# Two-layer transformer encoder with three gated attention branches and an MLP

A Trainium2 kernel in Tile, and a series of changes to it. Each change is traced through the code, then its result is given.

The kernel runs two encoder layers over 512 tokens of 1024 features: three attention branches with tanh-formed gates, an output projection, a squared-ReLU MLP and two layer norms. Each fp32 matmul operand is split into an F32R part `hi` and a remainder `lo`, and `mm3` accumulates three of their products in one PSUM bank. `Stream` loads weight tiles from the sync queue in planned order, splits them on the scalar and vector engines, and `take` hands them out first in, first out. `attention` walks 64 slots of branch, head and query block with scores traced two slots ahead, while the generator queues `Work` and `Chores` weave in projections, gates and head preparation. Slot counts per tag and generated semaphores order the engines.

## The inputs

The reference program's inputs, by name, type and shape:

~~~text
x: float32 [1, 512, 1024]
w_in: float32 [2, 1024, 5376]
b_gate: float32 [2, 3072]
q_norm_b: float32 [2, 64]
k_norm_b: float32 [2, 64]
rpb_c: float32 [2, 4, 15, 31]
w_branch_a: float32 [2, 256, 1024]
w_branch_b: float32 [2, 512, 1024]
w_branch_c: float32 [2, 256, 1024]
w_out: float32 [2, 1024, 1024]
ln1_g: float32 [2, 1024]
ln1_b: float32 [2, 1024]
w_up: float32 [2, 1024, 4096]
w_down: float32 [2, 4096, 1024]
ln2_g: float32 [2, 1024]
ln2_b: float32 [2, 1024]
~~~

## The kernel

This version passes the check below.

~~~python
from collections import deque
from contextlib import ExitStack, nullcontext
import numpy as np
import concourse.bass as bass
import concourse.tile as tile
from concourse import mybir
from concourse._compat import with_exitstack
from concourse.masks import make_identity
F32 = mybir.dt.float32
F32R = mybir.dt.float32r
AF = mybir.ActivationFunctionType
ALU = mybir.AluOpType
AX = mybir.AxisListType
P = 128
L = 2
S = 512
D = 1024
FF = 4096
KB = D // P
TB = S // P
HD = 64
GRID_W = 64
ROWS = S // GRID_W
CC = 16
RAWS = 2
NEG = -1e30
ALPHA = (2 * L) ** 0.25
LN_EPS = 1e-5
RMS_EPS = 1e-6
SCALE = HD ** -0.5
A_CONFIGS = ((128, 1), (512, 4), (2048, 16))
C_KEYS = {0: (0, 2), 1: (0, 3), 2: (1, 4), 3: (2, 4)}
C_OFF = {0: 0, 1: 256, 2: 640, 3: 1024}
C_WID = 1280
class Split:
    def __init__(self, hi, lo):
        self.hi, self.lo = hi, lo
    def __getitem__(self, i):
        return Split(self.hi[i], self.lo[i])
    def map(self, f):
        return Split(f(self.hi), f(self.lo))
class Work:
    def __init__(self):
        self.queue = deque()
        self.owed = 0.0
    def add(self, *generators):
        self.queue.extend(generators)
    def step(self):
        try:
            return next(self.queue[0])
        except StopIteration:
            self.queue.popleft()
            return 0
    def pump(self, cost):
        self.owed += cost
        while self.queue and self.owed > 0:
            c = self.step()
            if c is None:
                break
            self.owed -= c
        self.owed = min(self.owed, 0.0)
    def finish(self, generator):
        while generator in self.queue:
            if self.step() is None:
                raise RuntimeError("blocked")
    def flush(self):
        while self.queue:
            if self.step() is None:
                raise RuntimeError("blocked")
class Chores:
    def __init__(self):
        self.queue = []
        self.turn = 0
    def add(self, generator):
        self.queue.append([generator, 0])
    def step(self, waits):
        for c in self.queue:
            if waits and c[1] > self.turn:
                continue
            try:
                n = next(c[0])
            except StopIteration:
                self.queue.remove(c)
                return True
            if n is not None:
                c[1] = self.turn + n
                return True
        return False
    def pump(self):
        self.turn += 1
        self.step(True)
        if len(self.queue) > 2:
            self.step(True)
    def flush(self):
        while self.queue:
            if not self.step(False):
                raise RuntimeError("blocked")
@with_exitstack
def encoder(ctx: ExitStack, tc: tile.TileContext, x, w_qkv, w_c, w_gate, b_gate, qn, kn, rpb,
            w_ba, w_bb, w_bc, w_out, ln1_g, ln1_b, w_up, w_down, ln2_g, ln2_b,
            mask_a, rope_a, rope_b, out):
    nc = tc.nc
    const = ctx.enter_context(tc.tile_pool(name="const", bufs=1))
    wts = ctx.enter_context(tc.tile_pool(name="wts", bufs=1))
    glob = ctx.enter_context(tc.tile_pool(name="glob", bufs=1))
    dram = ctx.enter_context(tc.tile_pool(name="dram", bufs=1, space=bass.MemoryType.DRAM))
    psum = ctx.enter_context(tc.tile_pool(name="psum", bufs=8, space=bass.MemoryType.PSUM))
    def bank(name):
        return psum.tile([P, 512], F32, tag="ps", name=name)
    def f32(ap):
        return ap.bitcast(F32)
    ident = const.tile([P, P], F32, name="ident")
    make_identity(nc, ident)
    nhalf = const.tile([P, 16], F32, name="nhalf")
    nc.vector.memset(nhalf, -0.5)
    def mm3(ps, lhs, rhs, start, stop):
        nc.tensor.matmul(ps, lhs.hi, rhs.hi, start=start, stop=False)
        nc.tensor.matmul(ps, lhs.hi, rhs.lo, start=False, stop=False)
        nc.tensor.matmul(ps, lhs.lo, rhs.hi, start=False, stop=stop)
    extra = [None]
    def cuts(i):
        return [slice(0, 512), slice(512, 1024)] if i < 2 else [slice(None)]
    class Stream:
        def __init__(self):
            self.todo, self.issued, self.ready = deque(), deque(), deque()
            self.used = [0, 0]
            self.turn, self.burst = 0, 1
            self.split_count = self.issue_count = 0
        def plan(self, srcs, more=None):
            more = more or [0] * len(srcs)
            self.todo.extend(zip(srcs, more))
        def split(self):
            raw, more, _ = self.issued.popleft()
            pool, n = (extra[0], 3) if more else (wts, 5)
            self.used[more] += 1
            hi = pool.tile([P, 1024], F32R, tag="whi", name="whi", bufs=n)
            lo = pool.tile([P, 1024], F32R, tag="wlo", name="wlo", bufs=n)
            for s in cuts(self.split_count):
                nc.scalar.activation(hi[:, s], raw[:, s], AF.Copy)
                nc.vector.tensor_tensor(lo[:, s], raw[:, s], f32(hi[:, s]), op=ALU.subtract)
            self.split_count += 1
            w = Split(hi, lo)
            w.more = more
            self.ready.append(w)
        def issue(self):
            while self.todo and len(self.issued) < RAWS:
                src, more = self.todo.popleft()
                raw = wts.tile([P, 1024], F32, tag="raw", name="raw", bufs=RAWS)
                for s in cuts(self.issue_count):
                    nc.sync.dma_start(raw[:, s], src[:, s])
                self.issue_count += 1
                self.issued.append((raw, more, self.turn))
        def advance(self):
            self.turn += 1
            n = self.burst
            while n and self.issued and self.issued[0][2] < self.turn:
                more = self.issued[0][1]
                if self.used[more] == (5, 3)[more]:
                    break
                self.split()
                n -= 1
            self.issue()
        def take(self, k):
            if not self.ready:
                self.issue()
                self.split()
            w = self.ready.popleft()
            self.advance()
            v = w.map(lambda t: t.rearrange("p (k n) -> p k n", k=k))
            v.more = w.more
            return v
        def free(self, w):
            self.used[w.more] -= 1
    stream = Stream()
    def split_psum(dst, ps, scale=None):
        if scale is None:
            nc.scalar.activation(dst.hi, ps, AF.Copy)
            nc.vector.tensor_tensor(dst.lo, ps, f32(dst.hi), op=ALU.subtract)
        else:
            nc.scalar.activation(dst.hi, ps, AF.Copy, scale=scale)
            nc.vector.scalar_tensor_tensor(dst.lo, ps, scale, f32(dst.hi), op0=ALU.mult, op1=ALU.subtract)
    xT = Split(glob.tile([P, TB, KB, P], F32R, name="xTh"), glob.tile([P, TB, KB, P], F32R, name="xTl"))
    def transpose_in(tb, row):
        for g in range(2):
            ps = bank("pst")
            for j in range(4):
                k = 4 * g + j
                nc.tensor.transpose(ps[:, j * P:(j + 1) * P], row[:, k * P:(k + 1) * P], ident)
            split_psum(xT[:, tb, 4 * g:4 * g + 4], ps.rearrange("p (a b) -> p a b", a=4))
    def load_x(pool, src):
        xs = []
        for tb in range(TB):
            t = pool.tile([P, D], F32, tag=f"x{tb}", name="x")
            nc.sync.dma_start(t, src[tb * P:(tb + 1) * P, :])
            xs.append(t)
        return xs
    def add_stats(pool, z, ps, n, scale, st):
        s = slice(n * 512, (n + 1) * 512)
        nc.vector.scalar_tensor_tensor(z[:, s], z[:, s], scale, ps, op0=ALU.mult, op1=ALU.add)
        if st is not None:
            nc.vector.bn_stats(st[:, n], z[:, s])
    def layer_norm(pool, z, st, gb, after=None):
        mv = pool.tile([P, 2], F32, tag="mv", name="mv", bufs=4)
        nc.vector.bn_aggr(mv, st.rearrange("p a b -> p (a b)"))
        ve = pool.tile([P, 2], F32, tag="ve", name="ve", bufs=4)
        nc.vector.tensor_scalar(ve[:, :1], mv[:, 1:2], LN_EPS, None, op0=ALU.add)
        nc.gpsimd.tensor_tensor(ve[:, 1:], ve[:, :1], nhalf[:, :1], op=ALU.pow)
        nc.vector.scalar_tensor_tensor(z, z, mv[:, 0:1], gb[:, 0], op0=ALU.subtract, op1=ALU.mult)
        for s in (slice(0, 512), slice(512, 1024)):
            nc.vector.scalar_tensor_tensor(z[:, s], z[:, s], ve[:, 1:], gb[:, 1, s], op0=ALU.mult, op1=ALU.add)
            if after:
                after(s)
    def stats_tile(pool):
        return pool.tile([P, 2, 6], F32, tag="st", name="st", bufs=4)
    def load_gb(pool, g, b):
        t = pool.tile([P, 2, D], F32, tag="gb", name="gb", bufs=1)
        for i, v in enumerate((g, b)):
            nc.sync.dma_start(t[:, i], bass.AP(tensor=v.tensor, offset=v.offset, ap=[[0, P], [1, D]]))
        return t
    ropea = const.tile([P, 2, TB, 16], F32, name="ropea")
    ropeb = const.tile([P, 2, TB, HD], F32, name="ropeb")
    def by_columns(t):
        return t.rearrange("p (r q c) -> p q r c", r=ROWS, q=TB, c=CC)
    def blocks(t):
        return t.rearrange("p (q r c) -> p q r c", r=ROWS, q=TB, c=CC)
    def as_is(t):
        return t
    def attention(l, keep, qk, open_heads):
        work = Work()
        V, raws = {}, {}
        flags = set()
        chores = Chores()
        def value_tile():
            return pool.tile([P, TB, 2, 2 * HD], F32R, tag="v", name="v", bufs=3)
        def put_value(v, ps):
            split_psum(Split(v[..., :HD], v[..., HD:]), ps)
        def raw_tile(name, n):
            raws[name] = qk.tile([P, TB, n], F32, tag="rw", name="rw", bufs=1)
        def project(n, evac, cost, before=None, order=None):
            per = 1024 // n
            nw = KB // per
            w, ps = [], {}
            order = order or [(tb, i) for tb in range(TB) for i in range(nw)]
            for tb, i in order:
                if before:
                    before(tb, i)
                while len(w) <= i:
                    w.append(stream.take(per))
                if i == 0:
                    ps[tb] = bank("psq")[:, :n]
                for j in range(per):
                    k = i * per + j
                    mm3(ps[tb], xT[:, tb, k], w[i][:, j], k == 0, k == KB - 1)
                    yield cost
                if i == nw - 1:
                    if tb == TB - 1:
                        for c in w:
                            stream.free(c)
                    evac(tb, ps[tb])
        def a_qk(tb, ps):
            if tb == 0:
                raw_tile("a", 512)
            nc.scalar.activation(raws["a"][:, tb], ps, AF.Copy)
            v = raws["a"][:, tb].rearrange("p (h d) -> p h d", d=HD)
            x1 = v[:, :, 0:16]
            t1 = qk.tile([P, 8, 16], F32, tag="ra1", name="ra1", bufs=1)
            t2 = qk.tile([P, 8, 16], F32, tag="ra2", name="ra2", bufs=1)
            cos = ropea[:, 0, tb][:, None, :].to_broadcast([P, 8, 16])
            s0 = ropea[:, 1, tb, 0:8][:, None, :].to_broadcast([P, 8, 8])
            s1 = ropea[:, 1, tb, 8:16][:, None, :].to_broadcast([P, 8, 8])
            nc.vector.tensor_tensor(t1, x1, cos, op=ALU.mult)
            nc.vector.tensor_tensor(t2[:, :, 0:8], v[:, :, 8:16], s0, op=ALU.mult)
            nc.vector.tensor_tensor(t2[:, :, 8:16], v[:, :, 0:8], s1, op=ALU.mult)
            nc.vector.tensor_tensor(x1, t1, t2, op=ALU.add)
        def a_v(tb, ps):
            if tb == 0:
                V["a"] = [value_tile(), value_tile()]
            for i in range(2):
                put_value(V["a"][i][:, tb], ps[:, i * P:(i + 1) * P].rearrange("p (h d) -> p h d", d=HD))
        def b_kv(tb, ps):
            if tb == 0:
                assert "a1" in flags
                raw_tile("b", 640)
                V["b"] = value_tile()
            nc.scalar.activation(raws["b"][:, tb, 512:], ps[:, :P], AF.Copy)
            put_value(V["b"][:, tb], ps[:, P:].rearrange("p (h d) -> p h d", d=HD))
        def b_q(tb, ps):
            nc.scalar.activation(raws["b"][:, tb, :512], ps, AF.Copy)
            chores.add(norm_rotate(tb))
        def norm_rotate(tb):
            raw = raws["b"][:, tb]
            r = raw.rearrange("p (h d) -> p h d", d=HD)
            sq = pool.tile([P, 10, HD], F32, tag="sq", name="sq", bufs=2)
            nc.scalar.activation(sq, r, AF.Square)
            cs = pool.tile([P, 2, 2, HD], F32, tag="cs", name="cs", bufs=1)
            nc.vector.tensor_tensor(cs, gqk, ropeb[:, :, tb][:, None].to_broadcast([P, 2, 2, HD]), op=ALU.mult)
            yield 1
            ss = pool.tile([P, 2, 10], F32, tag="ss", name="ss", bufs=2)
            nc.vector.tensor_reduce(ss[:, 0], sq, axis=AX.X, op=ALU.add)
            nc.vector.tensor_scalar(ss[:, 0], ss[:, 0], 1.0 / HD, RMS_EPS, op0=ALU.mult, op1=ALU.add)
            nc.gpsimd.tensor_tensor(ss[:, 1], ss[:, 0], nhalf[:, :10], op=ALU.pow)
            yield 2
            nc.vector.tensor_tensor(r, r, ss[:, 1][:, :, None].to_broadcast([P, 10, HD]), op=ALU.mult)
            t2 = pool.tile([P, 10, HD], F32, tag="sq", name="t2", bufs=2)
            spans = ((0, 8), (8, 10))
            for i, (h0, h1) in enumerate(spans):
                r4, t4 = (t[:, h0:h1].rearrange("p h (a b d) -> p h a b d", a=2, b=2) for t in (r, t2))
                sin = cs[:, i, 1].rearrange("p (a b d) -> p a b d", a=2, b=2)
                for b in range(2):
                    nc.gpsimd.tensor_tensor(t4[:, :, :, b], r4[:, :, :, 1 - b],
                                            sin[:, None, :, b].to_broadcast([P, h1 - h0, 2, 16]), op=ALU.mult)
            yield 2
            for i, (h0, h1) in enumerate(spans):
                nc.vector.tensor_tensor(r[:, h0:h1], r[:, h0:h1],
                                        cs[:, i, 0][:, None, :].to_broadcast([P, h1 - h0, HD]), op=ALU.mult)
            nc.vector.tensor_tensor(r, r, t2, op=ALU.add)
            if tb == TB - 1:
                flags.add("b")
        def wide(out, name):
            w = stream.take(KB)
            ps = bank(name)
            out.append(ps)
            for k in range(KB):
                mm3(ps, w[:, k], xT[:, :, k], k == 0, k == KB - 1)
                yield 1
            stream.free(w)
        c_rows = {}
        def c_project(m):
            got = []
            yield from wide(got, "psc")
            c_rows[m] = keep.tile([P, S], F32, tag="t", name="ct", bufs=2)
            nc.scalar.activation(blocks(c_rows[m]), by_columns(got[0]), AF.Copy)
        def c_values(m):
            while m == 0 and "a" not in flags:
                yield None
            V["c", m] = value_tile()
            ps = bank("psv")
            for tb in range(TB):
                nc.tensor.transpose(ps[:, tb * P:(tb + 1) * P], c_rows[m][:, tb * P:(tb + 1) * P], ident)
            put_value(V["c", m], ps.rearrange("p (t h d) -> p t h d", t=TB, d=HD))
            yield 0.5
        pairs = {}
        def transposed(raw, col):
            ps = bank("psk")
            for tb in range(TB):
                nc.tensor.transpose(ps[:, tb * P:(tb + 1) * P], raw[:, tb, col:col + P], ident)
            return ps
        def head_k(ps, h, src=as_is, dst=as_is):
            k = Split(pool.tile([P, S], F32R, tag="kh", name="kh", bufs=3),
                      pool.tile([P, S], F32R, tag="kl", name="kl", bufs=3))
            own = slice(h * HD, (h + 1) * HD)
            for i in (h, 1 - h):
                to = slice(i * HD, (i + 1) * HD)
                nc.scalar.activation(dst(k.hi[to]), src(ps[own]), AF.Copy)
                nc.vector.tensor_tensor(dst(k.lo[to]), src(ps[own]), dst(f32(k.hi[own])), op=ALU.subtract)
            return k
        def head_q(ps, h, src=as_is, dst=as_is):
            q = pool.tile([P, S], F32R, tag="qs", name="qs", bufs=3)
            own, other = (slice(i * HD, (i + 1) * HD) for i in (h, 1 - h))
            nc.scalar.activation(dst(q[own]), src(ps[own]), AF.Copy, scale=SCALE)
            cut = [slice(None)] if src is as_is else [(slice(None), i) for i in range(TB)]
            for i in cut:
                nc.vector.scalar_tensor_tensor(dst(q[other])[i], src(ps[own])[i], SCALE, dst(f32(q[own]))[i],
                                               op0=ALU.mult, op1=ALU.subtract)
            return q
        def c_pair(m):
            got = []
            yield from wide(got, "psc")
            yield from wide(got, "psc")
            chores.add(prepare("c", m, *got, (by_columns, blocks)))
            yield 1
        def prepare(name, m, qt, kt, how=()):
            while name == "c" and ("ac", "ca")[m] not in flags:
                yield None
            ks, qs = [], []
            for i in range(2):
                if kt is not None:
                    ks.append(head_k(kt, i, *how))
                    yield 1
            for i in range(2):
                qs.append(head_q(qt, i, *how))
            if name == "b":
                if kt is not None:
                    pairs["kb"] = ks
                ks = [pairs["kb"][m // 2]] * 2
            pairs[name, m] = ks, qs
            yield 1
        def make_pair(name, m):
            kt = None
            if name == "a":
                qt, kt = transposed(raws["a"], m * P), transposed(raws["a"], 256 + m * P)
            else:
                if m == 0:
                    kt = transposed(raws["b"], 512)
                qt = transposed(raws["b"], m * P)
            flags.add(f"{name}{m}")
            return prepare(name, m, qt, kt)
        bias = {}
        def load_bias(h):
            bias[h] = pool.tile([P, C_WID], F32, tag="bias", name="bias", bufs=2)
            nc.sync.dma_start(bias[h], rpb[l, h])
        def keys_of(name, qb):
            return C_KEYS[qb] if name == "c" else (0, TB)
        def scores(name, h, qb):
            ks, qs = pairs[name, h // 2]
            q, k = qs[h % 2], ks[h % 2]
            k0, k1 = keys_of(name, qb)
            n = (k1 - k0) * P
            ps = bank("pss")[:, :n]
            nc.tensor.matmul(ps, q[:, qb * P:(qb + 1) * P], k.hi[:, k0 * P:k1 * P], start=True, stop=False)
            nc.tensor.matmul(ps, q[:, qb * P:(qb + 1) * P], k.lo[:, k0 * P:k1 * P], start=False, stop=True)
            p = pool.tile([P, S], F32, tag="p", name="p", bufs=4)[:, :n]
            st = pool.tile([P, 4], F32, tag="stat", name="stat", bufs=4)
            if name == "b":
                s = ps
                nc.vector.tensor_reduce(st[:, 0:1], ps, axis=AX.X, op=ALU.max)
            else:
                s = p
                add = maska[:, (3 - qb) * P:(3 - qb) * P + S] if name == "a" else bias[h][:, C_OFF[qb]:C_OFF[qb] + n]
                nc.vector.tensor_tensor_reduce(s, ps, add, 1.0, -3e38, ALU.add, ALU.max, st[:, 0:1])
            nc.vector.tensor_scalar(st[:, 1:2], st[:, 0:1], -1.0, None, op0=ALU.mult)
            nc.scalar.activation(p, s, AF.Exp, bias=st[:, 1:2], accum_out=st[:, 2:3])
            def normalize():
                nc.vector.reciprocal(st[:, 3:4], st[:, 2:3])
                (nc.vector if name == "c" else nc.gpsimd).tensor_scalar(p, p, st[:, 3:4], 1.0, op0=ALU.mult, op1=ALU.mult)
            return p, normalize
        pts = {}
        def turn(name, h, qb, p):
            if qb == 0:
                pts["now"] = Split(pool.tile([P, TB, S], F32R, tag="pth", name="pth", bufs=1),
                                   pool.tile([P, TB, S], F32R, tag="ptl", name="ptl", bufs=1))
            pt = pts["now"]
            k0, k1 = keys_of(name, qb)
            n = k1 - k0
            ps = bank("psp")[:, :n * P]
            for j in range(n):
                nc.tensor.transpose(ps[:, j * P:(j + 1) * P], p[:, j * P:(j + 1) * P], ident)
            split_psum(pt[:, k0:k1, qb * P:(qb + 1) * P], ps.rearrange("p (k q) -> p k q", q=P))
        oT = {}
        def values(name, h):
            v = {"a": lambda: V["a"][h // 2][:, :, h % 2], "b": lambda: V["b"][:, :, h // 4],
                 "c": lambda: V["c", h // 2][:, :, h % 2]}[name]()
            pt = pts["now"]
            po = bank("pso")
            order = (1, 2, 0, 3) if name == "c" else range(TB)
            for i, kb in enumerate(order):
                q0, q1 = keys_of(name, kb)
                sl = slice(q0 * P, q1 * P)
                nc.tensor.matmul(po[:, sl], v[:, kb], pt.hi[:, kb, sl], start=i == 0, stop=False, skip_group_check=True)
                nc.tensor.matmul(po[:, sl], v[:, kb], pt.lo[:, kb, sl], start=False, stop=i == TB - 1, skip_group_check=True)
            half = (h % 2) * HD
            if half == 0:
                oT["part"] = pool.tile([P, S], F32, tag="of", name="of", bufs=1)
            of = oT["part"]
            dst, a, b = of[half:half + HD], po[:HD], po[HD:]
            if name == "c":
                dst = by_columns(dst)
                a, b = blocks(a), blocks(b)
            nc.scalar.activation(dst, a, AF.Copy)
            nc.vector.tensor_tensor(dst, dst, b, op=ALU.add)
            if half:
                m = h // 2
                slot = {"a": (0, 1), "c": (2, 3), "b": (4, 0, 1, 2)}[name][m]
                o = Split(keep.tile([P, S], F32R, tag=f"oh{slot}", name="oh", bufs=1),
                          keep.tile([P, S], F32R, tag=f"ol{slot}", name="ol", bufs=1))
                split_psum(o, of)
                oT[name, m] = o
        merged = [None] * KB
        def gate(br, m, out):
            got = []
            yield from wide(got, "psg")
            j = br * KB + m
            nc.scalar.activation(out, got[0], AF.Tanh, bias=hb[:, j:j + 1], scale=0.5)
        def gates_a(ms):
            for m in ms:
                merged[m] = keep.tile([P, S], F32, tag=f"mg{m}", name="mg", bufs=1)
                yield from gate(0, m, merged[m])
        wbr = {}
        def branch(name, m, t):
            nk = 4 if name == "b" else 2
            per = 8 // nk
            if m % per == 0:
                wbr[name] = stream.take(8)
            w = wbr[name]
            ps = bank("psb")
            for k in range(nk):
                mm3(ps, w[:, (m % per) * nk + k], oT[name, k], k == 0, k == nk - 1)
                yield 1
            if m % per == per - 1:
                stream.free(w)
            nc.vector.scalar_tensor_tensor(t, t, 1.0, ps, op0=ALU.add, op1=ALU.mult)
        def branch_a():
            for m in range(KB):
                yield from branch("a", m, merged[m])
        def gated(name, m):
            t = keep.tile([P, S], F32, tag="t", name="t", bufs=2)
            yield from gate({"b": 1, "c": 2}[name], m, t)
            yield from branch(name, m, t)
            nc.gpsimd.tensor_tensor(merged[m], merged[m], t, op=ALU.add)
        def branch_c():
            for m in range(KB):
                yield from gated("c", m)
        g = lambda br, ms: [w_gate[l, br * KB + m] for m in ms]
        stream.plan(g(0, (0, 1)) + [w_qkv[l, i] for i in (10, 11)])
        stream.plan([w_c[l, i] for i in (0, 2, 4, 1, 3)])
        stream.plan([w_qkv[l, i] for i in (6, 7, 8, 9)] + [w_c[l, 5]])
        stream.plan(g(0, range(2, 8)) + [w_ba[l, 0], w_ba[l, 1]])
        for m in range(KB):
            stream.plan(g(2, [m]) + ([w_bc[l, m // 4]] if m % 4 == 0 else []))
        cp = [c_pair(0), c_pair(1)]
        bq = project(512, b_q, 1)
        def before(tb, i):
            if l == 0:
                if i == 0 and tb < 2:
                    late.popleft()()
                if (tb, i) in ((0, 3), (1, 3)):
                    late.popleft()()
            elif i == 0 and tb in (1, 2):
                late.popleft()()
        order = None
        if l == 0:
            order = [(tb, i) for i in range(4) for tb in range(2)] + [(tb, i) for tb in (2, 3) for i in range(4)]
        work.add(project(512, a_qk, 1, before, order))
        with tc.manual_schedule() if l == 0 else nullcontext():
            work.flush()
        pool = open_heads()
        hb = keep.tile([P, 3 * KB], F32, tag="hb", name="hb")
        nc.sync.dma_start(hb, b_gate[l])
        nc.vector.tensor_scalar(hb, hb, 0.5, None, op0=ALU.mult)
        gqk = pool.tile([P, 2, 2, HD], F32, tag="gqk", name="gqk", bufs=1)
        for i, w in enumerate((qn, kn)):
            nc.sync.dma_start(gqk[:, i], bass.AP(tensor=w.tensor, offset=w[l].offset, ap=[[0, P], [HD, 2], [1, HD]]))
        if l == 0:
            nc.sync.dma_start(ropeb, rope_b)
        maska = pool.tile([P, 3 * P + S], F32, tag="bias", name="maska", bufs=2)
        nc.sync.dma_start(maska, mask_a)
        work.add(project(256, a_v, 0.5))
        work.pump(4)
        chores.add(make_pair("a", 0))
        while chores.queue:
            chores.pump()
            work.pump(2)
        work.flush()
        load_bias(0)
        work.add(gates_a((0, 1)), project(256, b_kv, 0.5), cp[0], c_project(0), cp[1], c_values(0), bq,
                 c_project(1), gates_a((2,)), c_values(1), gates_a(range(3, 8)), branch_a(), branch_c())
        slots = [(name, h, qb) for name, n in (("a", 4), ("c", 4), ("b", 8)) for h in range(n) for qb in range(TB)]
        rate = {"a": 2.1, "c": 2.85, "b": 1.6}
        def need(key):
            if key[:2] == ("c", 0) or key[:2] == ("c", 2):
                work.finish(cp[key[1] // 2])
            if key == ("b", 0):
                work.finish(bq)
            if key[1] % 2 == 0 and (key[0], key[1] // 2) not in pairs:
                if key == ("b", 0) and "b0" not in flags:
                    chores.flush()
                    chores.add(make_pair("b", 0))
                chores.flush()
        probs = deque()
        def ahead(i):
            if i < len(slots):
                nxt = slots[i]
                if nxt[2] == 0:
                    need(nxt[:2])
                p, normalize = scores(*nxt)
                probs.append(p)
                if nxt[2] == TB - 1:
                    flags.add(nxt[0] + "abcdefgh"[nxt[1]])
                return normalize
            return lambda: None
        ahead(0)()
        ahead(1)()
        for i, (name, h, qb) in enumerate(slots):
            normalize = ahead(i + 2)
            chores.pump()
            work.pump(rate[name])
            normalize()
            if qb == 0 and i:
                values(*slots[i - 1][:2])
                if (name, h) == ("a", 2):
                    flags.add("a")
            turn(name, h, qb, probs.popleft())
            if name == "a" and h == 1 and qb == 0:
                chores.add(make_pair("a", 1))
            if qb == 2 and (name, h) in (("a", 3), ("c", 0), ("c", 1)):
                load_bias(1 if name == "a" else h + 2)
            if "b" in flags and "cc" in flags and "b0" not in flags:
                chores.add(make_pair("b", 0))
            if name == "b" and h % 2 == 1 and h < 7 and qb == 0:
                chores.add(make_pair("b", h // 2 + 1))
            chores.pump()
            work.pump(rate[name])
        work.flush()
        stream.plan([a for m in range(KB) for a in g(1, [m]) + ([w_bb[l, m // 2]] if m % 2 == 0 else [])])
        def tail():
            steps = 0
            for m in range(KB):
                for _ in gated("b", m):
                    steps += 1
                    if steps == 4:
                        values(*slots[-1][:2])
                yield merged[m]
        return tail
    def token_major(lhs, n_k, half_done, done, between=None):
        ps = [[bank("psd") for _ in range(2)] for _ in range(TB)]
        held = []
        def step(k, w, tb, n):
            mm3(ps[tb][n], lhs[k][:, tb * P:(tb + 1) * P], w[:, n], k == 0, k == n_k - 1)
        for k in range(n_k):
            w = stream.take(2)
            if k < n_k - 4:
                for tb in range(TB):
                    for n in range(2):
                        step(k, w, tb, n)
                stream.free(w)
            else:
                held.append((k, w))
        for tb in range(TB):
            for n in range(2):
                for k, w in held:
                    step(k, w, tb, n)
                half_done(tb, n, ps[tb][n])
                if n == 0 and between:
                    between(tb)
            done(tb)
        for k, w in held:
            stream.free(w)
    late = deque()
    x_dram = x
    right = ExitStack()
    xp = right.enter_context(tc.tile_pool(name="x", bufs=1, side="right", reuse_waits="tile"))
    stream.plan([w_qkv[0, i] for i in range(6)])
    for tb in range(TB):
        t = xp.tile([P, D], F32, tag=f"x{tb}", name="x")
        for i in range(2 if tb == 0 else 1):
            s = slice(i * 512, (i + 1) * 512) if tb == 0 else slice(None)
            nc.sync.dma_start(t[:, s], x[tb * P:(tb + 1) * P, s])
        late.append(lambda tb=tb, t=t: transpose_in(tb, t))
        if tb == 0:
            stream.issue()
    nc.sync.dma_start(ropea, rope_a)
    for l in range(L):
        with ExitStack() as left:
            def pool(stack, name, side="left"):
                return stack.enter_context(tc.tile_pool(name=f"{name}{l}", bufs=1, side=side, reuse_waits="tile"))
            keep = pool(left, "keep")
            with ExitStack() as inner:
                def open_heads():
                    right.close()
                    return pool(inner, "heads")
                tail = attention(l, keep, pool(inner, "qk"), open_heads)()
                sums = [next(tail)]
            xp = pool(right, "x", "right")
            extra[0] = pool(right, "wts", "right")
            stream.plan([w_out[l, k] for k in range(KB)], [0] * 4 + [1] * 3 + [0])
            for half in range(2):
                more = [int(m % 8 in (1, 4, 6)) for m in range(16)]
                stream.plan([w_up[l, half * 16 + m] for m in range(16)], more)
                stream.plan([w_down[l, half * 16 + m] for m in range(16)], more[:12] + [1] * 3 + [0])
            if l < L - 1:
                stream.plan([w_qkv[l + 1, i] for i in range(6)])
            with ExitStack() as inner:
                mix = pool(inner, "mix", "right")
                gb = load_gb(mix, ln1_g[l], ln1_b[l])
                xs = load_x(xp, x_dram)
                mg = []
                for m in range(KB):
                    if m:
                        sums.append(next(tail))
                    t = Split(mix.tile([P, S], F32R, tag=f"mh{m}", name="mh"),
                              mix.tile([P, S], F32R, tag=f"ml{m}", name="ml"))
                    split_psum(t, sums[m], scale=0.5)
                    mg.append(t)
                left.close()
                st = [stats_tile(mix) for _ in range(TB)]
                def half_done(tb, n, ps):
                    add_stats(mix, xs[tb], ps, n, ALPHA, st[tb])
                def done(tb):
                    layer_norm(mix, xs[tb], st[tb], gb)
                    late.append(lambda: transpose_in(tb, xs[tb]))
                def between(tb):
                    if tb > 1:
                        late.popleft()()
                stream.burst = 2
                token_major(mg, KB, half_done, done, between)
                stream.burst = 1
            mlp = pool(left, "mlp")
            gb = load_gb(mlp, ln2_g[l], ln2_b[l])
            if l < L - 1:
                x_dram = dram.tile([S, D], F32, name="x_dram")
            for half in range(2):
                hid = []
                def hidden(m, ps):
                    r = mlp.tile([P, S], F32, tag="r", name="r", bufs=2)
                    nc.scalar.activation(r, ps, AF.Relu)
                    nc.vector.tensor_tensor(r, r, r, op=ALU.mult)
                    t = Split(mlp.tile([P, S], F32R, tag=f"hh{m}", name="hh"),
                              mlp.tile([P, S], F32R, tag=f"hl{m}", name="hl"))
                    split_psum(t, r)
                    hid.append(t)
                for m0 in range(0, 16, 4):
                    cut = [(0, 2), (2, 4)] if half == 0 and m0 == 0 else [(0, 4)]
                    ws, ps = [], []
                    for a, b in cut:
                        for i in range(4):
                            if a == 0:
                                ws.append(stream.take(KB))
                                ps.append(bank("psu"))
                            for k in range(KB):
                                mm3(ps[i][:, a * P:b * P], ws[i][:, k], xT[:, a:b, k], k == 0, k == KB - 1)
                            if b == TB:
                                stream.free(ws[i])
                                hidden(m0 + i, ps[i])
                            elif i in (0, 2):
                                late.popleft()()
                st = [stats_tile(mlp) for _ in range(TB)]
                def half_done(tb, n, ps):
                    add_stats(mlp, xs[tb], ps, n, 1.0 if half else ALPHA, st[tb] if half else None)
                def done(tb):
                    if not half:
                        return
                    z = xs[tb]
                    dst = (out if l == L - 1 else x_dram)[tb * P:(tb + 1) * P, :]
                    layer_norm(mlp, z, st[tb], gb, lambda s: nc.sync.dma_start(dst[:, s], z[:, s]))
                    if l < L - 1:
                        late.append(lambda: transpose_in(tb, z))
                def between(tb):
                    if half and l < L - 1 and tb > 1:
                        late.popleft()()
                stream.burst = 1 + half
                token_major(hid, 16, half_done, done, between)
                stream.burst = 1
    right.close()
def _tables():
    pos = np.arange(S)
    d = np.arange(3 * P + S)[None, :] - 3 * P - np.arange(P)[:, None]
    count = np.zeros(d.shape)
    for window, dil in A_CONFIGS:
        radius = window // (2 * dil)
        count += (d % dil == 0) & (np.abs(d) <= radius * dil)
    mask_a = np.where(count > 0, np.log(np.maximum(count, 1)), NEG).astype(np.float32)
    def angles(p, half, theta):
        inv = np.float32(theta) ** (-np.arange(half, dtype=np.float32) / np.float32(half))
        return (p.astype(np.float32)[:, None] * inv.astype(np.float32)[None, :]).astype(np.float32)
    def table(*angs):
        cos = np.concatenate([np.concatenate([np.cos(a)] * 2, -1) for a in angs], -1)
        sin = np.concatenate([np.concatenate([-np.sin(a), np.sin(a)], -1) for a in angs], -1)
        t = np.stack([cos, sin]).astype(np.float32)
        return np.ascontiguousarray(t.reshape(2, TB, P, -1).transpose(2, 0, 1, 3))
    rope_a = table(angles(pos, 8, 500000.0))
    rope_b = table(angles(pos // GRID_W, 16, 10000.0), angles(pos % GRID_W, 16, 10000.0))
    q = np.arange(TB)[:, None, None]
    c = (q * CC + np.arange(CC)[None, None, :])
    r = np.arange(ROWS)[None, :, None]
    cq = np.broadcast_to(c, (TB, ROWS, CC)).reshape(TB, P)
    rq = np.broadcast_to(r, (TB, ROWS, CC)).reshape(TB, P)
    c0 = np.clip(cq - CC // 2, 0, GRID_W - CC)
    idx = []
    for qb in range(TB):
        k0, k1 = C_KEYS[qb]
        ck, rk = cq[k0:k1].reshape(-1), rq[k0:k1].reshape(-1)
        ok = (ck[None] >= c0[qb][:, None]) & (ck[None] < c0[qb][:, None] + CC)
        at = (rk[None] - rq[qb][:, None] + 7) * 31 + np.clip(ck[None] - cq[qb][:, None] + 15, 0, 30)
        idx.append(np.where(ok, at, 15 * 31))
    return mask_a, rope_a, rope_b, np.concatenate(idx, -1)
def _by_features(w, n):
    k, m = w.shape
    return w.reshape(k // P, P, m // n, n).transpose(2, 1, 0, 3).reshape(m // n, P, -1)
def _by_rows(w, n):
    k = w.shape[0]
    per = 1024 // n
    return w.reshape(k // P // per, per, P, n).transpose(0, 2, 1, 3).reshape(-1, P, 1024)
def _swap(g):
    return np.stack([g, g.reshape(-1, 2, 2, 16)[:, :, ::-1].reshape(g.shape)], 1)
def kernel(x, w_in, b_gate, q_norm_b, k_norm_b, rpb_c, w_branch_a, w_branch_b, w_branch_c, w_out,
           ln1_g, ln1_b, w_up, w_down, ln2_g, ln2_b):
    import concourse.bacc as bacc
    from concourse.bass_utils import run_bass_kernel_spmd
    given = {k: np.asarray(v) for k, v in locals().items() if k not in ("bacc", "run_bass_kernel_spmd")}
    w_in = given["w_in"]
    mask_a, rope_a, rope_b, idx = _tables()
    cuts = {"a_qk": (0, 512), "a_v": (512, 768), "b_q": (768, 1280), "b_kv": (1280, 1536)}
    flat = given["rpb_c"].reshape(L, 4, -1)
    flat = np.concatenate([flat, np.full((L, 4, 1), NEG, flat.dtype)], -1)
    def branch(w):
        k = w.shape[0]
        m = 8 // (k // P)
        return w.reshape(k // P, P, 8 // m, m, P).transpose(2, 1, 3, 0, 4).reshape(-1, P, 1024)
    arrays = {
        "x": given["x"].reshape(S, D),
        "w_qkv": np.stack([np.concatenate([_by_rows(w[:, a:b], b - a) for a, b in cuts.values()]) for w in w_in]),
        "w_c": np.stack([_by_features(w[:, 1536:2304], P) for w in w_in]),
        "w_gate": np.stack([_by_features(w[:, 2304:], P) for w in w_in]),
        "b_gate": given["b_gate"].reshape(L, 24, P).transpose(0, 2, 1),
        "qn": _swap(given["q_norm_b"]),
        "kn": _swap(given["k_norm_b"]),
        "rpb": flat[:, :, idx],
        "w_ba": np.stack([branch(w) for w in given["w_branch_a"]]),
        "w_bb": np.stack([branch(w) for w in given["w_branch_b"]]),
        "w_bc": np.stack([branch(w) for w in given["w_branch_c"]]),
        "w_out": given["w_out"].reshape(L, KB, P, D),
        "ln1_g": given["ln1_g"], "ln1_b": given["ln1_b"],
        "w_up": np.stack([_by_features(w, P) for w in given["w_up"]]),
        "w_down": given["w_down"].reshape(L, FF // P, P, D),
        "ln2_g": given["ln2_g"], "ln2_b": given["ln2_b"],
        "mask_a": mask_a, "rope_a": rope_a, "rope_b": rope_b,
    }
    arrays = {f"in_{k}": np.ascontiguousarray(v) for k, v in arrays.items()}
    nc = bacc.Bacc("TRN2", target_bir_lowering=False, num_devices=1)
    args = [nc.dram_tensor(k, v.shape, mybir.dt.from_np(v.dtype), kind="ExternalInput").ap() for k, v in arrays.items()]
    args.append(nc.dram_tensor("out", (S, D), F32, kind="ExternalOutput").ap())
    with tile.TileContext(nc) as tc:
        encoder(tc, *args)
    r = run_bass_kernel_spmd(nc, [arrays], core_ids=[0])
    return r.results[0]["out"].reshape(1, S, D)
~~~

## The check

Each version is built for the chip and then run in the instruction-level simulator with its race detector on. The run must end, and the outputs must be finite and agree with the reference within bounds. A version can fail by a data race (a PSUM bank conflict among them), a semaphore race, a deadlock, NaN or inf, wrong values, a read of memory that it has not written, or a refusal by the build. The simulator fills memory that was never written with NaN and refuses most reads of bytes that still belong to an earlier tile. Tile gives a tile its slot at its first write; tiles of one tag take their slots in the order in which the code first writes them, while other ready work may be reordered; a deadlock over slots is found when the kernel is built.

## Change 1, to the kernel above

~~~diff
--- before.py
+++ after.py
@@ -289,19 +289,20 @@
             chores.add(norm_rotate(tb))
         def norm_rotate(tb):
             raw = raws["b"][:, tb]
-            r = raw.rearrange("p (h d) -> p h d", d=HD)
-            sq = pool.tile([P, 10, HD], F32, tag="sq", name="sq", bufs=2)
-            nc.scalar.activation(sq, r, AF.Square)
             cs = pool.tile([P, 2, 2, HD], F32, tag="cs", name="cs", bufs=1)
             nc.vector.tensor_tensor(cs, gqk, ropeb[:, :, tb][:, None].to_broadcast([P, 2, 2, HD]), op=ALU.mult)
-            yield 1
-            ss = pool.tile([P, 2, 10], F32, tag="ss", name="ss", bufs=2)
+            r = raw.rearrange("p (h d) -> p h d", d=HD)
+            sq = pool.tile([P, 10, HD], F32, tag="sq", name="sq", bufs=1)
+            nc.gpsimd.tensor_tensor(sq, r, r, op=ALU.mult)
+            yield 0.35
+            ss = pool.tile([P, 2, 10], F32, tag="ss", name="ss", bufs=1)
             nc.vector.tensor_reduce(ss[:, 0], sq, axis=AX.X, op=ALU.add)
             nc.vector.tensor_scalar(ss[:, 0], ss[:, 0], 1.0 / HD, RMS_EPS, op0=ALU.mult, op1=ALU.add)
             nc.gpsimd.tensor_tensor(ss[:, 1], ss[:, 0], nhalf[:, :10], op=ALU.pow)
-            yield 2
+            yield 0.85
             nc.vector.tensor_tensor(r, r, ss[:, 1][:, :, None].to_broadcast([P, 10, HD]), op=ALU.mult)
-            t2 = pool.tile([P, 10, HD], F32, tag="sq", name="t2", bufs=2)
+            yield 0.75
+            t2 = pool.tile([P, 10, HD], F32, tag="sq", name="t2", bufs=1)
             spans = ((0, 8), (8, 10))
             for i, (h0, h1) in enumerate(spans):
                 r4, t4 = (t[:, h0:h1].rearrange("p h (a b d) -> p h a b d", a=2, b=2) for t in (r, t2))
@@ -309,11 +310,13 @@
                 for b in range(2):
                     nc.gpsimd.tensor_tensor(t4[:, :, :, b], r4[:, :, :, 1 - b],
                                             sin[:, None, :, b].to_broadcast([P, h1 - h0, 2, 16]), op=ALU.mult)
-            yield 2
+            yield 0.1
             for i, (h0, h1) in enumerate(spans):
                 nc.vector.tensor_tensor(r[:, h0:h1], r[:, h0:h1],
                                         cs[:, i, 0][:, None, :].to_broadcast([P, h1 - h0, HD]), op=ALU.mult)
+            yield 0.8
             nc.vector.tensor_tensor(r, r, t2, op=ALU.add)
+            yield 0.75
             if tb == TB - 1:
                 flags.add("b")
         def wide(out, name):
~~~

The change moves the squaring in `norm_rotate` to `nc.gpsimd`, writes `cs` first, cuts tags `sq` and `ss` to one slot, and splits the chore into more steps with fractional waits. Two things are to be checked: whether interleaved `norm_rotate` chores can share single `sq`, `ss` and `cs` slots without a circular wait, and whether `Chores` with fractional waits sets `"b"` only after every block is rotated.

`sq` and `t2` now both ask tag `sq` for `bufs=1`, so the counts agree; `ss` and `cs` have one slot each. Squares are freed by `tensor_reduce`, whose only slot wait is for `ss`. `ss` is freed by the multiply of `r` by `ss[:, 1]`, which needs no further slot. `t2` is freed by the last add, after the cosine multiply from the chore's own `cs`. `cs` is freed by the sine and cosine multiplies, and the sine multiplies need the slot for `t2`. Each such wait leads to a tile earlier in tag `sq`, or to `ss` or `cs` of an earlier chore, provided that no chore overtakes another. Then no circle closes.

`pump` raises `turn` by 1, and `step` skips a chore while `c[1] > self.turn`. Every wait here lies between 0 and 1, so a chore is barred for the rest of its turn and free in the next. `step` scans from the head, and `flush` too tries the head first. A later `norm_rotate` chore therefore steps in a turn only after the earlier `norm_rotate` chores have stepped or ended. Chore 3 sets `"b"` one segment after its own add, behind the adds of chores 0 to 2.

Verdict: it passes the check.

Result: the version passed the check.

## Change 2, to the kernel above

~~~diff
--- before.py
+++ after.py
@@ -96,7 +96,7 @@
             if not self.step(False):
                 raise RuntimeError("blocked")
 @with_exitstack
-def encoder(ctx: ExitStack, tc: tile.TileContext, x, w_qkv, w_c, w_gate, b_gate, qn, kn, rpb,
+def encoder(ctx: ExitStack, tc: tile.TileContext, x, x_t, w_qkv, w_c, w_gate, b_gate, qn, kn, rpb,
             w_ba, w_bb, w_bc, w_out, ln1_g, ln1_b, w_up, w_down, ln2_g, ln2_b,
             mask_a, rope_a, rope_b, out):
     nc = tc.nc
@@ -630,12 +630,16 @@
     right = ExitStack()
     xp = right.enter_context(tc.tile_pool(name="x", bufs=1, side="right", reuse_waits="tile"))
     stream.plan([w_qkv[0, i] for i in range(6)])
+    def split_x(tb, t, cut):
+        for s in cut:
+            nc.scalar.activation(xT.hi[:, tb, s], t[:, s], AF.Copy)
+            nc.vector.tensor_tensor(xT.lo[:, tb, s], t[:, s], f32(xT.hi[:, tb, s]), op=ALU.subtract)
     for tb in range(TB):
-        t = xp.tile([P, D], F32, tag=f"x{tb}", name="x")
-        for i in range(2 if tb == 0 else 1):
-            s = slice(i * 512, (i + 1) * 512) if tb == 0 else slice(None)
-            nc.sync.dma_start(t[:, s], x[tb * P:(tb + 1) * P, s])
-        late.append(lambda tb=tb, t=t: transpose_in(tb, t))
+        t = xp.tile([P, KB, P], F32, tag=f"x{tb}", name="xt")
+        cut = [slice(0, 4), slice(4, 8)] if tb == 0 else [slice(0, 8)]
+        for s in cut:
+            nc.sync.dma_start(t[:, s], x_t[tb, :, s])
+        late.append(lambda tb=tb, t=t, cut=cut: split_x(tb, t, cut))
         if tb == 0:
             stream.issue()
     nc.sync.dma_start(ropea, rope_a)
@@ -788,6 +792,7 @@
         return w.reshape(k // P, P, 8 // m, m, P).transpose(2, 1, 3, 0, 4).reshape(-1, P, 1024)
     arrays = {
         "x": given["x"].reshape(S, D),
+        "x_t": given["x"].reshape(TB, P, KB, P).transpose(0, 3, 2, 1),
         "w_qkv": np.stack([np.concatenate([_by_rows(w[:, a:b], b - a) for a, b in cuts.values()]) for w in w_in]),
         "w_c": np.stack([_by_features(w[:, 1536:2304], P) for w in w_in]),
         "w_gate": np.stack([_by_features(w[:, 2304:], P) for w in w_in]),
~~~

The change passes a host-transposed `x_t` to `encoder` and fills the first layer's `xT` by splitting loaded blocks in `split_x` instead of transposing them on the tensor engine. Two things are to be checked: whether the axes of `x_t` match the partition, `KB` and token order of `xT`, and whether `before` pops every `late` entry ahead of the first matmul that reads its block.

`x` has 512 rows of 1024 features. `reshape(TB, P, KB, P)` indexes it as block, token, feature block, feature, and `transpose(0, 3, 2, 1)` turns that into block, feature, feature block, token. `x_t[tb, :, s]` thus puts the feature on the partition and leaves `KB` and token along it, which fits the `[P, KB, P]` tile. `xT` is `[P, TB, KB, P]`. In `transpose_in`, a transpose gives `in.T`, as the Trainium skill's page "TensorE: Matmul & The Clock Gate" states, so there too features are partitions and tokens are last. `split_x` writes `xT.hi[:, tb, s]` and `xT.lo[:, tb, s]` over slices covering 0 to 8. `x_t` stands right after `x` both in `arrays` and in the parameters.

`late` holds four entries in block order. For layer 0 the order of `project` is (0,0), (1,0), (0,1), (1,1), (0,2), (1,2), (0,3), (1,3), then blocks 2 and 3. `before` pops at (0,0), (1,0), (0,3) and (1,3), each time ahead of that step's matmuls. Blocks 0 and 1 are split just before their first use, and blocks 2 and 3 before (2,0).

Verdict: it passes the check.

Result: the version passed the check.

## Change 3, to the kernel above

~~~diff
--- before.py
+++ after.py
@@ -384,7 +384,6 @@
                     pairs["kb"] = ks
                 ks = [pairs["kb"][m // 2]] * 2
             pairs[name, m] = ks, qs
-            yield 1
         def make_pair(name, m):
             kt = None
             if name == "a":
@@ -409,7 +408,7 @@
             ps = bank("pss")[:, :n]
             nc.tensor.matmul(ps, q[:, qb * P:(qb + 1) * P], k.hi[:, k0 * P:k1 * P], start=True, stop=False)
             nc.tensor.matmul(ps, q[:, qb * P:(qb + 1) * P], k.lo[:, k0 * P:k1 * P], start=False, stop=True)
-            p = pool.tile([P, S], F32, tag="p", name="p", bufs=4)[:, :n]
+            p = pool.tile([P, S], F32, tag="p", name="p", bufs=3)[:, :n]
             st = pool.tile([P, 4], F32, tag="stat", name="stat", bufs=4)
             if name == "b":
                 s = ps
@@ -422,7 +421,7 @@
             nc.scalar.activation(p, s, AF.Exp, bias=st[:, 1:2], accum_out=st[:, 2:3])
             def normalize():
                 nc.vector.reciprocal(st[:, 3:4], st[:, 2:3])
-                (nc.vector if name == "c" else nc.gpsimd).tensor_scalar(p, p, st[:, 3:4], 1.0, op0=ALU.mult, op1=ALU.mult)
+                nc.gpsimd.tensor_scalar(p, p, st[:, 3:4], 1.0, op0=ALU.mult, op1=ALU.mult)
             return p, normalize
         pts = {}
         def turn(name, h, qb, p):
@@ -502,7 +501,7 @@
                 yield from gated("c", m)
         g = lambda br, ms: [w_gate[l, br * KB + m] for m in ms]
         stream.plan(g(0, (0, 1)) + [w_qkv[l, i] for i in (10, 11)])
-        stream.plan([w_c[l, i] for i in (0, 2, 4, 1, 3)])
+        stream.plan([w_c[l, i] for i in (4, 0, 2, 1, 3)])
         stream.plan([w_qkv[l, i] for i in (6, 7, 8, 9)] + [w_c[l, 5]])
         stream.plan(g(0, range(2, 8)) + [w_ba[l, 0], w_ba[l, 1]])
         for m in range(KB):
~~~

The change drops the last yield of `prepare`, gives `p` three slots, normalizes every branch on `nc.gpsimd`, and plans `w_c` block 4 ahead of blocks 0 and 2. Two things are to be checked: whether the planned `w_c` order equals the order in which `c_pair` and `c_project` call `stream.take`, and whether three `p` slots cover the probabilities live between `ahead` and `turn`.

`w_c` holds columns 1536 to 2304 in six blocks of 128: blocks 0 and 1 are queries, 2 and 3 keys, 4 and 5 values. `Stream` keeps `todo`, `issued` and `ready` as queues, so the nth `take` gets the nth planned source. After the gate and `b_kv` weights, `work` runs `cp[0]`, `c_project(0)` and `cp[1]`. `c_pair(0)` takes two tiles as query and key, `c_project(0)` takes one as value rows, and `c_pair(1)` takes two. With `(4, 0, 2, 1, 3)` the first three takes return 4, 0, 2. Heads 0 and 1 of branch `c` then use value features as queries, query features as keys and key features as values. All blocks have one shape, so nothing refuses them.

In pass `i`, `probs` holds slots `i` and `i + 1` when `ahead(i + 2)` writes a third `p`; `turn` then transposes slot `i`. Three slots cover three live tiles. `p` lies in SBUF, which `nc.gpsimd` can read, and `prepare` sets `pairs` before it ends.

The wrong operands reach `merged` through `branch_c` in both layers, and the output carries wrong values.

Verdict: it gives wrong values.

Result: the version gave wrong values.

~~~text
output 0 (1, 512, 1024): relative error 5.878e-02 (under 2e-2 is asked for); farthest at (0, 470, 330): 2.139603853225708 for 2.7422890663146973
~~~
